# A change to a kernel

A Trainium2 kernel in raw Bass. Each change is traced through the code before it is run; then its result is given, and at the end why.

## The inputs

From the reference program:

~~~python
D_MODEL = 1024
BATCH = 1
SEQ = 512
DEPTH = 1
DEC_BATCH = 8
DEC_SEQ = 16
PAST_LEN = 256
CHUNK = 64
D_MIX = D_MODEL
D_CONV = D_MIX // 2
CONV_W = 3
N_HEADS = 8
HEAD_DIM = (D_MIX - D_CONV) // N_HEADS
N_KV_HEADS = 2
GROUP = N_HEADS // N_KV_HEADS
ROT_DIM = HEAD_DIM // 4
ROPE_THETA = 500000.0
N_IDX_HEADS = 8
IDX_DIM = 64
IDX_ROT_DIM = IDX_DIM // 4
TOP_K = 256
Q_BLOCK = 128
D_FF = 2816
EPS = 1e-6
SPLITS = (D_CONV, D_CONV, D_CONV,
          N_HEADS * HEAD_DIM, N_KV_HEADS * HEAD_DIM, N_KV_HEADS * HEAD_DIM,
          N_IDX_HEADS * IDX_DIM, IDX_DIM, N_IDX_HEADS)
D_IN = sum(SPLITS)
SPLIT_POINTS = tuple(int(s) for s in np.cumsum(SPLITS)[:-1])
kernel_name = 'hybrid_conv_dsa_macaron_stream_step'
_drawn_inputs = setup_inputs
def setup_inputs(seed: int = 0) -> dict:
    key = jax.random.key(seed)
    ks = jax.random.split(key, 24)
    f32 = jnp.float32
    nrm = lambda k, shape, s: jax.random.normal(k, shape, f32) * s
    gain = lambda k, n: 1.0 + nrm(k, (DEPTH, n), 0.02)
    return {
        'x_prompt': nrm(ks[0], (BATCH, SEQ, D_MODEL), 1.0),
        'x_sample': nrm(ks[1], (DEC_BATCH, DEC_SEQ, D_MODEL), 1.0),
        'cache_k': nrm(ks[2], (DEPTH, DEC_BATCH, PAST_LEN, N_KV_HEADS, HEAD_DIM), 1.0),
        'cache_v': nrm(ks[3], (DEPTH, DEC_BATCH, PAST_LEN, N_KV_HEADS, HEAD_DIM), 1.0),
        'cache_idx_k': nrm(ks[4], (DEPTH, DEC_BATCH, PAST_LEN, IDX_DIM), 1.0),
        'state_conv': nrm(ks[5], (DEPTH, DEC_BATCH, CONV_W - 1, D_CONV), 0.5),
        'ffn1_norm': gain(ks[6], D_MODEL),
        'ffn1_w_gate': nrm(ks[7], (DEPTH, D_MODEL, D_FF), D_MODEL ** -0.5),
        'ffn1_w_up': nrm(ks[8], (DEPTH, D_MODEL, D_FF), D_MODEL ** -0.5),
        'ffn1_w_down': nrm(ks[9], (DEPTH, D_FF, D_MODEL), D_FF ** -0.5),
        'mix_norm': gain(ks[10], D_MODEL),
        'w_in': nrm(ks[11], (DEPTH, D_MODEL, D_IN), D_MODEL ** -0.5),
        'conv_w': nrm(ks[12], (DEPTH, CONV_W, D_CONV), CONV_W ** -0.5),
        'q_norm': gain(ks[13], HEAD_DIM),
        'k_norm': gain(ks[14], HEAD_DIM),
        'idx_k_norm': gain(ks[15], IDX_DIM),
        'w_out': nrm(ks[16], (DEPTH, D_MIX, D_MODEL), D_MIX ** -0.5),
        'ffn2_norm': gain(ks[17], D_MODEL),
        'ffn2_w_gate': nrm(ks[18], (DEPTH, D_MODEL, D_FF), D_MODEL ** -0.5),
        'ffn2_w_up': nrm(ks[19], (DEPTH, D_MODEL, D_FF), D_MODEL ** -0.5),
        'ffn2_w_down': nrm(ks[20], (DEPTH, D_FF, D_MODEL), D_FF ** -0.5),
    }
def setup_inputs(seed=0):
    import zlib
    import numpy as np
    out = dict(_drawn_inputs(seed))
    spreads = {}
    factors = {'ffn1_norm': 3.549,
     'q_norm': 25.371,
     'k_norm': 8.607,
     'idx_k_norm': 3.037,
     'ffn2_norm': 8.0}
    for name, (base, spread) in spreads.items():
        noise = np.random.default_rng([zlib.crc32(name.encode()), seed]).standard_normal(out[name].shape)
        drawn = base * np.exp(spread * noise) if base else spread * noise
        out[name] = __import__('jax').numpy.asarray(drawn.astype(out[name].dtype))
    for name, factor in factors.items():
        out[name] = (out[name] * factor).astype(out[name].dtype)
    return out
~~~

## The kernel

This version passes the check below. Parts that the changes do not touch are left out, as marked.

~~~python
from contextlib import ExitStack
import numpy as np
import concourse.bass as bass
from concourse import mybir
F32 = mybir.dt.float32
F32R = mybir.dt.float32r
BF16 = mybir.dt.bfloat16
ALU = mybir.AluOpType
ACT = mybir.ActivationFunctionType
AX = mybir.AxisListType
P = 128
D = 1024
# ... lines 13 to 16 left out
TOK = SEQ + NB * NT
TT = TOK // P
HALF = TOK // 2
# ... lines 20 to 34 left out
PAIRS = (NF - PLAIN) // 2
SETS = 2 * PAIRS
TAIL = 16
REST_ORDER = ((0, 1, 2), (2, 0, 1))
REST, DSETS = 6, 8
DN = REST + DSETS
ALL_SETS = SETS + DSETS
# ... lines 42 to 51 left out
def trunk(nc, xt, gu1, dn1, gu2, dn2, wtok, wconv, wout, small, gains, kcache, vcache, ikcache,
          conv_past, tables, bf_tables, x_keep, y_out, k_out, v_out, ik_out, conv_out):
    with ExitStack() as ctx:
        def sb(name, shape, dt=F32):
            return ctx.enter_context(nc.sbuf_tensor(name, shape, dt))
        def sem(name):
            return ctx.enter_context(nc.semaphore(name))
        ps = ctx.enter_context(nc.psum_tensor("ps", [P, 8, 512], F32))
# ... lines 60 to 68 left out
        wh = sb("wh", [P, 2, 2048], F32R)
# ... lines 70 to 94 left out
        with ExitStack() as ffn_scope:
            fs = lambda name, shape, dt=F32: ffn_scope.enter_context(nc.sbuf_tensor(name, shape, dt))
# ... lines 97 to 100 left out
            with ExitStack() as quart_scope:
                quart_r = quart_scope.enter_context(nc.sbuf_tensor("quart_r", [P, 4, HALF], F32R))
            quart = fs("quart", [P, 4, HALF])
            snap = fs("snap", [P, 3, HALF])
# ... lines 105 to 123 left out
        rp = sb("rp", [P, 2, 512])
        conv_b0 = sb("conv_b", [P, TOK])
        conv_v, conv_b = (conv_v0, sqacc), (conv_b0, sq)
        conv_u = sb("conv_u", [P, 2 + SEQ + NB * (NT + 2)])
        conv_o = sb("conv_o", [P, 4, TOK])
        stat = sb("stat", [P, 3 * 40])
        head_ss = sb("head_ss", [P, 55])
        head_rs = sb("head_rs", [P, 55])
        wcols = sb("wcols", [P, NB])
        wfold = sb("wfold", [P, P])
        top8 = sb("top8", [P, 8])
        rinv = sb("rinv", [P, 8])
        qit = qit_k[:, 0:4 * SEQ].rearrange("p (j t) -> p j t", j=4)
        qit_s = qit_k[:, 4 * SEQ:].rearrange("p (b j t) -> p j b t", b=NB, j=4)
        qt = q_all[:, 0:4 * SEQ].rearrange("p (j t) -> p j t", j=4)
        qt_s = q_all[:, 4 * SEQ:].rearrange("p (b j t) -> p j b t", b=NB, j=4)
        kct = qit_k[:, 0:2048].rearrange("p (b s) -> p b s", b=NB)
        ikct = ikc_v[:, :].rearrange("p (b s) -> p b s", b=NB)
        vc = ikc_v[:, :].rearrange("p (b k d) -> p b k d", b=NB, k=2)
        zq_flat = spare[:, 0:TT * 512]
        wt = zq_flat[:, 0:1024].rearrange("p (s n) -> p s n", s=2)
        late_rp = zq_flat[:, 1024:2048].rearrange("p (s n) -> p s n", s=2)
        att = zq_flat[:, 2048:2560]
        rot = [(sqacc if n < 2 else sq)[:, 320 * (n % 2):320 * (n % 2) + 320] for n in range(4)]
        score_at = {1: 0, 2: 256, 3: 640, 4: 1152}
        width = {0: 128, 1: 256, 2: 384, 3: 512, 4: SD}
        scores = {t: score[:, a:a + width[t] + (PAD if t == 4 else 0)] for t, a in score_at.items()}
        mask_at = {0: 0, 1: 128, 2: 384, 3: 768, 4: 1280}
        masks = {t: mask[:, a:a + width[t]] for t, a in mask_at.items()}
        x_in = [sem(f"x_in{i}") for i in range(len(X_PARTS))]
        consts_in = sem("consts_in")
        ones_set = sem("ones_set")
        small_in = sem("small_in")
        raw_in = [sem("raw_in0"), sem("raw_in1")]
        part_in = [sem(f"part_in{i}") for i in range(4)]
        part_hi = sem("part_hi")
        quarter_lo = sem("quarter_lo")
        part_lo = sem("part_lo")
        quarter_hi = sem("quarter_hi")
        hi_ready = sem("hi_ready")
        lo_ready = sem("lo_ready")
        unit_done = sem("unit_done")
        down_done = sem("down_done")
        prod_done = sem("prod_done")
        snap_ready = sem("snap_ready")
        sum_ready = sem("sum_ready")
        set_hi = sem("set_hi")
        set_lo = sem("set_lo")
        out_ready = sem("out_ready")
        quart_tanh = sem("quart_tanh")
        gated = sem("gated")
        pair_hid = sem("pair_hid")
        xn_ready = sem("xn_ready")
        xt_ready = sem("xt_ready")
        xo_hi = sem("xo_hi")
        xo_lo = sem("xo_lo")
        x_kept = sem("x_kept")
        x_back = [sem("x_back0"), sem("x_back1")]
        xh_ready = sem("xh_ready")
        xl_ready = sem("xl_ready")
        sq_ready = sem("sq_ready")
        sq_added = sem("sq_added")
        colsum_done = sem("colsum_done")
        var_ready = sem("var_ready")
        rstd_ready = sem("rstd_ready")
        diag_ready = sem("diag_ready")
        bcast_done = sem("bcast_done")
        rbc_ready = sem("rbc_ready")
        glu_g_ready = sem("glu_g_ready")
        glu_free = sem("glu_free")
        tanh_ready = sem("tanh_ready")
        glu_m_ready = sem("glu_m_ready")
        hid_ready = sem("hid_ready")
# ... lines 197 to 203 stand in the diff
        proj_job = sem("proj_job")
        proj_evac = sem("proj_evac")
        bank_full = {b: sem(f"bank{b}_full") for b in range(4, 8)}
        bank_free = {b: sem(f"bank{b}_free") for b in range(4, 8)}
        ikc_in = sem("ikc_in")
        kc_in = sem("kc_in")
        vc_in = sem("vc_in")
        dchain = sem("vector_chain")
        pchain = sem("gpsimd_chain")
        ki_ss_ready = sem("ki_ss_ready")
        k_ss_ready = sem("k_ss_ready")
        q_ss_ready = sem("q_ss_ready")
        head_rs_ready = sem("head_rs_ready")
        q_squared = sem("q_squared")
        ki_ready = sem("ki_ready")
        qi_ready = sem("qi_ready")
        k_ready = sem("k_ready")
        q_ready = sem("q_ready")
        wfold_ready = sem("wfold_ready")
        relu_used = sem("relu_used")
        dec_relu_used = sem("dec_relu_used")
        score_fill = sem("score_fill")
        mask0_ready = sem("mask0_ready")
        mask_ready = sem("mask_ready")
        conv_done = sem("conv_done")
        cvh_ready = sem("cvh_ready")
        cvl_ready = sem("cvl_ready")
        max_ready = sem("max_ready")
        p_ready = sem("p_ready")
        p_sample_ready = sem("p_sample_ready")
        pv_done = sem("pv_done")
        att_h_ready = sem("att_h_ready")
        kv_stored = sem("kv_stored")
        y_stored = sem("y_stored")
        bank_use, uses = {}, {b: 0 for b in range(4, 8)}
        def place(job, bank):
            bank_use[job] = (bank, uses[bank])
            uses[bank] += 1
        WITHOUT_PART = (12, 20, 28, 36)
        DOT_TILES = (3, 2)
        ATT_TILES = (3, 4, 2, 1, 0)
        ITEMS = [(t, n) for t in ATT_TILES for n in range(8)]
        for n, job in enumerate(["tki0", "tki1", "tqi0", "tqi1", "tqi2", "tqi3", "tqi4"]):
            place(job, 4 + n % 2)
        place("wcol", 6)
        for n, (t, h) in enumerate([(t, h) for t in DOT_TILES for h in range(8)]):
            place(("dot", t, h), 4 + n % 2)
        for b in range(NB):
            place(("dot", 4, b), 4 + b % 3)
        place("decsum", 7)
        for h in range(8):
            place(("dot", 1, h), 4 + h % 2)
        for n, job in enumerate(["tk0", "tk1", "tq0", "tq1", "tq2", "tq3", "tq4"]):
            place(job, 4 + n % 2)
        for n, item in enumerate(ITEMS):
            if n % 8 == 4 and n > 8 and ITEMS[n - 5][0] != 4:
                place(("att", ITEMS[n - 5][0]), 4)
            place(("logit", n), 4 + n % 2)
            place(("turn", n), 6)
            if item[1] == 7:
                place(("pv", item[0]), 7)
        place(("att", ATT_TILES[-1]), 6)
        def parts_by(n):
            if n < 10:
                return min(4 * (n + 1), 32)
            return 32 + n - 9 - sum(m <= n for m in WITHOUT_PART)
        def jobs_by(n):
            parts = parts_by(n)
            return 8 + parts // 8 if parts <= 32 else 12 + (parts - 32) // 4
        def item_of(job):
            return next(n for n in range(len(ITEMS)) if jobs_by(n) > job)
        PROJ_SPLITS = {0: U_CONV + 5, item_of(9): U_OUT}
        QUARTERS = {14 + q: (U_OUT + 1, q) for q in range(4)}
# ... lines 277 to 330 left out
        def operand(i, part, phase=0):
            if 1 <= i <= 3 or phase != 1 and i < 5:
                return xs[:, i, part, :].rearrange("p (c t) -> p c t", c=4)
            if phase == 0:
                side = part if i == 5 else 1 - part
                return xr[:, 4 * (i - 5):4 * (i - 4), HALF * side:HALF * (side + 1)]
            block = (xh, xl)[phase - 1]
            if i == 4:
                return quart_r[:, :, :] if part else block[:, 0:4, HALF:TOK]
# ... lines 340 to 342 left out
            return {0: block[:, 0:4, 0:HALF], 5: block[:, 4:8, HALF:TOK], 6: block[:, 4:8, 0:HALF]}[i]
        def operand_no(k, phase, i):
            return 21 * k + 7 * phase + OPERAND_ORDER[phase].index(i) + 1
        def hid_quadrant(phase, i, j):
            blocks = hid[:, 8 * (phase - 1) * TOK:8 * phase * TOK].rearrange("p (c t) -> p c t", c=8)
            return blocks[:, 4 * i:4 * (i + 1), HALF * j:HALF * (j + 1)]
# ... lines 349 to 354 left out
        def quadrant(i, j):
            return x[:, 4 * i:4 * (i + 1), HALF * j:HALF * (j + 1)]
# ... lines 357 to 376 left out
        def wait_chunk(eng, k, c):
            if c % 2:
                eng.wait_ge(set_added, DSETS * k + 4 + c // 2 + 1)
            else:
                eng.wait_ge(out_ready, 3 * (ALL_SETS * k + SETS + 4 + c // 2) + 3)
# ... lines 382 to 387 left out
        def _(sp):
# ... lines 389 to 392 left out
            def ffn(k, gu, dn, kept):
# ... lines 394 to 412 left out
                sp.wait_ge(set_lo, 3 * ALL_SETS * k + 3)
# ... lines 414 to 451 left out
            sp.dma_start(y_out[:, C - 1, HALF:TOK], x[:, C - 1, HALF:TOK]).then_inc(y_stored, 16)
            wait_chunk(sp, 1, C - 1)
            sp.dma_start(y_out[:, C - 1, 0:HALF], x[:, C - 1, 0:HALF]).then_inc(y_stored, 16)
# ... lines 455 to 457 left out
        def _(pe):
# ... lines 459 to 462 left out
            def token_halves(banks, ah, al, bh, bl, first, last):
                outs = [ps[:, b, 0:HALF] for b in banks]
                cols = [slice(0, HALF), slice(HALF, TOK)]
# ... lines 466 to 489 left out
            def first_part_of(c):
                ah, al, outs = weight(wh, 0, c), weight(wl, 0, c), [ps[:, b, 0:HALF] for b in range(2)]
                cols = [slice(0, HALF), slice(HALF, TOK)]
# ... lines 493 to 511 left out
            def product(slot, i, fresh, acc, last=True, phase=0):
                out, ah, al = ps[:, 4 * slot + acc, 0:HALF], wh_flat, wl_flat
# ... lines 514 to 518 left out
            def set_unit(k, p, slot, first=False):
                g = ALL_SETS * k + 2 * p + slot
# ... lines 521 to 529 left out
                product(slot, 0, True, 0, last=False).then_inc(prod_done, 1)
                if first:
                    pe.wait_ge(xo_lo, 21 * k + 2)
                product(slot, 1, True, 1).then_inc(prod_done, 1)
                pe.wait_ge(set_lo, 3 * g + 2)
                pe.wait_ge(snap_ready, 3 * g + 1)
                if first:
                    pe.wait_ge(xo_lo, 21 * k + 3)
                product(slot, 2, False, 0, last=False).then_inc(prod_done, 1)
                if first:
                    pe.wait_ge(xo_lo, 21 * k + 4)
                product(slot, 3, True, 2, last=False).then_inc(prod_done, 1)
                pe.wait_ge(lo_ready, U + 1)
                pe.wait_ge(snap_ready, 3 * g + 2)
                if first:
                    pe.wait_ge(xo_lo, 21 * k + 5)
                product(slot, 4, False, 0, last=False).then_inc(prod_done, 1)
                pe.wait_ge(set_lo, 3 * g + 3)
                pe.wait_ge(snap_ready, 3 * g + 3)
                if first:
                    pe.wait_ge(xo_lo, 21 * k + 6)
                product(slot, 5, False, 2).then_inc(prod_done, 1)
                pe.wait_ge(out_ready, 3 * g + 2)
# ... lines 553 to 555 left out
            def down_set(k, q):
                g, U, slot = ALL_SETS * k + SETS + q, U_FFN2 * k + GU + REST + q, q % 2
# ... lines 558 to 565 left out
                else:
                    pe.wait_ge(set_added, DSETS * k + q - 1)
                pe.wait_ge(set_lo, 3 * g + 1)
                wait_operand(0)
                product(slot, 0, True, 0, last=False, phase=phase).then_inc(prod_done, 1)
                wait_operand(1)
                product(slot, 1, True, 1, phase=phase).then_inc(prod_done, 1)
                pe.wait_ge(set_lo, 3 * g + 2)
                pe.wait_ge(snap_ready, 3 * g + 1)
                wait_operand(2)
                product(slot, 2, False, 0, last=False, phase=phase).then_inc(prod_done, 1)
# ... lines 577 to 579 left out
                product(slot, 3, True, 2, last=False, phase=phase).then_inc(prod_done, 1)
                pe.wait_ge(lo_ready, U + 1)
                pe.wait_ge(snap_ready, 3 * g + 2)
                wait_operand(4)
                product(slot, 4, False, 0, last=False, phase=phase).then_inc(prod_done, 1)
                pe.wait_ge(set_lo, 3 * g + 3)
                pe.wait_ge(snap_ready, 3 * g + 3)
                wait_operand(5)
                product(slot, 5, False, 2, phase=phase).then_inc(prod_done, 1)
                pe.wait_ge(out_ready, 3 * g + 2)
# ... lines 590 to 606 left out
            def ffn(k):
# ... lines 608 to 656 left out
                for q in range(DSETS):
# ... lines 658 to 796 left out
            for t in range(TT):
                pe.wait_ge(set_added, DSETS if TOK_BANKS[t] >= 4 else DSETS - 1)
# ... lines 799 to 802 left out
            pe.wait_ge(set_added, DSETS)
# ... lines 804 to 892 left out
        def _(act):
            def copy(out, in_, scale=1.0):
                return nc.scalar.activation(out, in_, ACT.Copy, scale=scale)
            def split_hi(U, k, slot, n):
                act.wait_ge(raw_in[slot], 16 * (k + slot))
                copy(wh[:, slot, 0:n], raw[:, slot, 0:n]).then_inc(hi_ready, 1)
            def operand_hi(stage, c):
                copy(xh[:, c, :], x[:, c, :], scale=gain(stage, c)).then_inc(xh_ready, 1)
# ... lines 901 to 907 left out
            def rstd_out(stage):
                act.wait_ge(bcast_done, stage + 1)
                copy(rbc[:, :], ps[:, 6:8, :].rearrange("p a b -> p (a b)")[:, 0:TOK]).then_inc(rbc_ready, 1)
# ... lines 911 to 913 left out
            def quarter_hi_of(U, q):
# ... lines 915 to 917 left out
                copy(quarter(wh, U, q), quarter(raw, U, q)).then_inc(quarter_hi if q < 3 else hi_ready, 1)
            def ffn(k):
# ... lines 920 to 922 left out
                for c in range(C):
# ... lines 924 to 934 left out
                    if k == 0 and c in (0, 1, 4, 5):
                        i = (0, 1, None, None, 2, 3)[c]
                        act.wait_ge(part_in[i], 16)
                        copy(first_part(wh, i), first_part(raw, i)).then_inc(part_hi if i < 3 else hi_ready, 1)
# ... lines 939 to 947 left out
                first = UF * k
                def plain_tanh(u):
                    act.wait_ge(glu_g_ready, PLAIN * k + u + 1)
                    nc.scalar.activation(glu_t[:, :], hid[:, (TAIL + u) * TOK:(TAIL + u + 1) * TOK], ACT.Tanh,
                                         scale=0.5).then_inc(tanh_ready, 1)
                def operand_out(i, sem_, count):
                    act.wait_ge(sem_, count)
                    copy(operand(i, 0), X_SOURCE[i]).then_inc(xo_hi, 1)
                def set_hi_of(p, slot, part):
                    g, h = ALL_SETS * k + 2 * p + slot, base // 2 + PLAIN // 2 + p
                    if part == 0:
                        act.wait_ge(raw_in[slot], 16 * (h + slot))
                    else:
                        act.wait_ge(sum_ready, 4 * g + (None, 3, 4, 2)[part])
                    copy(ring(wh_flat, part), set_source(slot, part))\
                        .then_inc(hi_ready if part == 3 else set_hi, 1)
                def snapshot(p, slot, i):
                    g = ALL_SETS * k + 2 * p + slot
                    act.wait_ge(prod_done, 6 * g + (1, 3, 4)[i])
                    if not (isinstance(g, int) and g == 0):
                        act.wait_ge(out_ready, 3 * g - (2, 0, 1)[i])
                    copy(snap[:, i, :], ps[:, 4 * slot + (0, 0, 2)[i], 0:HALF]).then_inc(snap_ready, 1)
                def quarter_tanh(p, i, block):
                    if i < 3:
                        act.wait_ge(out_ready, 3 * (ALL_SETS * k + 2 * p) + i + 1)
                        src = hid[:, bass.ds(block * TOK + (0, TOK + HALF, HALF)[i], HALF)]
                    else:
                        act.wait_ge(unit_done, first + PLAIN + 2 * p + 1)
                        src = ps[:, 0, 0:HALF]
                    nc.scalar.activation(quart[:, i, :], src, ACT.Tanh, scale=0.5).then_inc(quart_tanh, 1)
                def period(p, slot, block, ahead=True, early=False):
                    g = ALL_SETS * k + 2 * p + slot
                    gate = slot == 0
                    np_, ns = (p, 1) if gate else (p + 1, 0)
                    if not early:
                        snapshot(p, slot, 0)
                    if ahead:
                        act.wait_ge(prod_done, 6 * g + 2)
                        set_hi_of(np_, ns, 0)
                    else:
                        rest_hi(0)
                        act.wait_ge(prod_done, 6 * g + 2)
                        split_hi(None, (base + GU) // 2, 0, 1024)
                    if gate:
                        quarter_tanh(p, 0, block)
                    if not early:
                        snapshot(p, slot, 1)
                        snapshot(p, slot, 2)
                    if ahead:
                        act.wait_ge(prod_done, 6 * g + 4)
                        set_hi_of(np_, ns, 1)
                    if gate:
                        quarter_tanh(p, 1, block)
                    if ahead:
                        act.wait_ge(prod_done, 6 * g + 6)
                        set_hi_of(np_, ns, 2)
                    if gate:
                        quarter_tanh(p, 2, block)
                        quarter_tanh(p, 3, block)
                    act.wait_ge(unit_done, first + PLAIN + 2 * p + slot + 1)
                    if ahead:
                        set_hi_of(np_, ns, 3)
                    else:
                        split_hi(None, (base + GU) // 2, 1, 1024)
                def rest_hi(n):
                    copy(rest_operand(n, 0), rest_blocks(n)).then_inc(hh_ready, 1)
                def hid_operand_hi(phase, i):
                    copy(operand(i, 0, phase), H_SOURCE[phase][i]).then_inc(xo_hi, 1)
                def down_set_hi(q, part):
                    g, U, slot = ALL_SETS * k + SETS + q, base + GU + REST + q, q % 2
                    if part == 0:
                        act.wait_ge(raw_in[slot], 16 * (U // 2 + slot))
                    else:
# ... lines 1021 to 1036 stand in the diff
                        hid_operand_hi(2, 0)
                    if ahead:
                        act.wait_ge(prod_done, 6 * g + 2)
                        down_set_hi(q + 1, 0)
                    if q == 0:
                        act.wait_ge(xt_ready, 12 * k + 9)
# ... lines 1043 to 1054 stand in the diff
                    if q == 3:
                        hid_operand_hi(2, 3)
                    if k == 0 and q == 5:
                        act.wait_ge(xo_lo, operand_no(k, 2, 6))
                    if k == 0 and q > 4:
                        for c in (2 * q - 10, 2 * q - 9):
                            wait_chunk(act, 0, c)
                            operand_hi(1, c)
                            square(1, c)
                    if ahead:
                        act.wait_ge(prod_done, 6 * g + 6)
                        down_set_hi(q + 1, 2)
                    act.wait_ge(unit_done, first + GU + REST + q + 1)
                    if ahead:
                        down_set_hi(q + 1, 3)
                    elif k == 0:
                        mixer_hi(U_TOK + 1)
                act.wait_ge(unit_done, first + 1)
                split_hi(None, base // 2 + 1, 0, 2048)
                plain_tanh(0)
                operand_out(0, xn_ready, C * (k + 1))
                act.wait_ge(unit_done, first + 2)
                split_hi(None, base // 2 + 1, 1, 2048)
                plain_tanh(1)
                operand_out(1, xn_ready, C * (k + 1))
                operand_out(2, xt_ready, 12 * k + 2)
                operand_out(3, xt_ready, 12 * k + 2)
                act.wait_ge(unit_done, first + 3)
                set_hi_of(0, 0, 0)
                set_hi_of(0, 0, 1)
                operand_out(4, xt_ready, 12 * k + 4)
                plain_tanh(2)
                operand_out(5, xt_ready, 12 * k + 4)
                act.wait_ge(unit_done, first + 4)
                set_hi_of(0, 0, 3)
                snapshot(0, 0, 0)
                set_hi_of(0, 0, 2)
                snapshot(0, 0, 1)
                act.wait_ge(xo_lo, 21 * k + 6)
                operand_out(6, xt_ready, 12 * k + 3)
                snapshot(0, 0, 2)
                plain_tanh(3)
                period(0, 0, pair_block(0), early=True)
                period(0, 1, pair_block(0))
                with act.Fori(1, PAIRS - 1) as i:
                    for s in range(2):
                        period(i, s, 2 * (i - 1))
                period(PAIRS - 1, 0, pair_block(PAIRS - 1))
                period(PAIRS - 1, 1, pair_block(PAIRS - 1), ahead=False)
                for n in (1, 2):
                    rest_hi(n)
                hid_operand_hi(1, 1)
                act.wait_ge(xt_ready, 12 * k + 5)
                hid_operand_hi(1, 3)
                act.wait_ge(xt_ready, 12 * k + 6)
                hid_operand_hi(1, 2)
                for v in range(4):
                    act.wait_ge(unit_done, first + GU + v + 1)
                    split_hi(None, (base + GU + v + 2) // 2, v % 2, 1024)
                    if v == 0:
                        act.wait_ge(hl_ready, 3 * k + 1)
                        hid_operand_hi(1, 0)
                    if v == 1:
                        act.wait_ge(xt_ready, 12 * k + 8)
                        hid_operand_hi(1, 4)
                        act.wait_ge(hl_ready, 3 * k + 3)
                        hid_operand_hi(1, 5)
                        hid_operand_hi(1, 6)
                act.wait_ge(unit_done, first + GU + 5)
                for part in range(3):
                    down_set_hi(0, part)
                act.wait_ge(unit_done, first + GU + REST)
                down_set_hi(0, 3)
                for q in range(DSETS):
                    down_period(q)
            def tok_out(g, t):
# ... lines 1131 to 1135 left out
                for a, b, dst in pieces:
                    ins = copy(dst, p[:, a:b], scale=s)
                ins.then_inc(tok_evac, 1)
            def turned_out(job, dst, n, scale=1.0):
# ... lines 1140 to 1145 left out
                copy(dst, src, scale=scale).then_inc(bank_free[bank(job)], 1)
# ... lines 1147 to 1168 left out
            def weights_out(n):
# ... lines 1170 to 1174 left out
                copy(wt[:, n % 2, 0:width[t]], ps[:, 6, 0:width[t]]).then_inc(bank_free[6], 1)
            def conv_hi(i):
                act.wait_ge(conv_done, i + 1)
                copy(xh[:, i, :], conv_o[:, i, :]).then_inc(cvh_ready, 1)
            def attended_hi(i):
# ... lines 1180 to 1184 left out
                copy(attended(xh, t), turned_bank(t)).then_inc(att_h_ready, 1)
# ... lines 1186 to 1195 left out
            act.wait_ge(set_added, DSETS)
# ... lines 1197 to 1267 left out
        def _(dve):
# ... lines 1269 to 1289 left out
            def add_squares(stage, c):
# ... lines 1291 to 1293 left out
                dve.tensor_tensor(sqacc[:, :], sqacc[:, :], (sq, sq_odd)[c % 2][:, :], ALU.add)\
                    .then_inc(sq_added, 1)
            def mean_squares(stage):
                dve.wait_ge(colsum_done, stage + 1)
                dve.tensor_scalar(var[:, :], ps[:, 7, 0:TT], 1.0 / D, EPS, ALU.mult, ALU.add)\
# ... lines 1299 to 1307 left out
            def both(b):
                return ps[:, b:b + 2, 0:HALF]
            def halves(ap):
                return ap.rearrange("p (a b) -> p a b", a=2)
            def add_residual(c, b, scale):
                dve.scalar_tensor_tensor(out=halves(x[:, c, :]), in0=both(b), scalar=scale,
                                         in1=halves(x[:, c, :]), op0=ALU.mult, op1=ALU.add)\
                    .then_inc(rest_added, 1)
            def ffn(k):
# ... lines 1317 to 1352 left out
                def plain_hid(u):
                    e, h = PLAIN * k + u, hid[:, (TAIL + u) * TOK:(TAIL + u + 1) * TOK]
                    dve.wait_ge(tanh_ready, e + 1)
                    dve.scalar_tensor_tensor(out=h, in0=glu_t[:, :], scalar=1.0, in1=h,
                                             op0=ALU.add, op1=ALU.mult).then_inc(glu_m_ready, 1)
# ... lines 1358 to 1369 left out
                def set_rest(p, slot, part):
                    g = ALL_SETS * k + 2 * p + slot
# ... lines 1372 to 1378 left out
                def set_sums(p, slot):
                    g, h = ALL_SETS * k + 2 * p + slot, base // 2 + PLAIN // 2 + p
# ... lines 1381 to 1385 left out
                    dve.tensor_tensor(s1, a[2], a[3], ALU.add).then_inc(sum_ready, 1)
# ... lines 1387 to 1389 left out
                def set_last_sum(p, slot):
                    g, a = ALL_SETS * k + 2 * p + slot, raw[:, slot, Q4:2 * Q4]
# ... lines 1392 to 1394 left out
                def hid_at(block, i):
                    return hid[:, bass.ds(block * TOK + (0, TOK + HALF, HALF, TOK)[i], HALF)]
                def out_of(p, slot, i, block):
                    g = ALL_SETS * k + 2 * p + slot
                    dve.wait_ge(prod_done, 6 * g + (2, 5, 6)[i])
                    dve.wait_ge(snap_ready, 3 * g + (1, 3, 2)[i])
                    if slot:
                        dve.wait_ge(gated, 4 * (PAIRS * k + p) + i + 1)
                    dve.tensor_tensor(quart[:, i, :] if slot else hid_at(block, i),
                                      ps[:, 4 * slot + (1, 0, 2)[i], 0:HALF], snap[:, (0, 2, 1)[i], :], ALU.add)\
                        .then_inc(out_ready, 1)
                def gate_or_mul(p, slot, i, block):
                    g, h = ALL_SETS * k + 2 * p + slot, hid_at(block, i)
                    fourth = ps[:, 4 * slot, 0:HALF]
                    if i == 3:
                        dve.wait_ge(unit_done, first + PLAIN + 2 * p + slot + 1)
                    else:
                        dve.wait_ge(out_ready, 3 * g + i + 1)
                    if slot == 0:
                        dve.wait_ge(quart_tanh, 4 * (PAIRS * k + p) + i + 1)
                        dve.scalar_tensor_tensor(out=h, in0=quart[:, i, :], scalar=1.0,
                                                 in1=fourth if i == 3 else h, op0=ALU.add, op1=ALU.mult)\
# ... lines 1417 to 1421 left out
                def period(p, slot, block, ahead=True, early=False, second=False):
                    np_, ns = (p, 1) if slot == 0 else (p + 1, 0)
                    if ahead and not early:
                        set_sums(np_, ns)
                    out_of(p, slot, 0, block)
                    if early:
                        out_of(p, slot, 1, block)
                    if ahead:
                        set_rest(np_, ns, 0)
                    if early:
                        set_sums(np_, ns)
                    if ahead:
                        set_last_sum(np_, ns)
                    else:
                        rest_lo(0)
                        split_lo(base + GU + 1, 0, 1024)
                    gate_or_mul(p, slot, 0, block)
                    if early:
                        out_of(p, slot, 2, block)
                    if second:
                        out_of(p, slot, 1, block)
                    if ahead:
                        set_rest(np_, ns, 1)
                    if not early and not second:
                        out_of(p, slot, 1, block)
                    if not early:
                        out_of(p, slot, 2, block)
                    gate_or_mul(p, slot, 1, block)
                    if ahead:
                        set_rest(np_, ns, 2)
                    gate_or_mul(p, slot, 2, block)
                    gate_or_mul(p, slot, 3, block)
                    if second:
                        plain_hid(3)
                    if ahead:
                        set_rest(np_, ns, 3)
                    else:
                        split_lo(base + GU + 2, 1, 1024)
                def rest_lo(n):
                    dve.wait_ge(hh_ready, 3 * k + n + 1)
                    dve.tensor_tensor(rest_operand(n, 1), rest_blocks(n), rest_operand(n, 0).bitcast(F32),
                                      ALU.subtract).then_inc(hl_ready, 1)
                def hid_operand_lo(phase, i):
                    dve.wait_ge(xo_hi, operand_no(k, phase, i))
                    dve.tensor_tensor(operand(i, 1, phase), H_SOURCE[phase][i],
                                      operand(i, 0, phase).bitcast(F32), ALU.subtract).then_inc(xo_lo, 1)
                def down_set_lo(q, part):
                    g, slot = ALL_SETS * k + SETS + q, q % 2
                    if part == 3:
                        dve.wait_ge(hi_ready, base + GU + REST + q + 1)
                    else:
                        dve.wait_ge(set_hi, 3 * g + part + 1)
                    dve.tensor_tensor(ring(wl_flat, part), set_source(slot, part),
                                      ring(wh_flat, part).bitcast(F32), ALU.subtract)\
                        .then_inc(lo_ready if part == 3 else set_lo, 1)
                def down_sums(q):
                    g, U, slot = ALL_SETS * k + SETS + q, base + GU + REST + q, q % 2
                    a = [raw[:, slot, Q4 * n:Q4 * (n + 1)] for n in range(4)]
                    s2, s1 = sums[:, 0:Q4], sums[:, Q4:2 * Q4]
                    dve.wait_ge(raw_in[slot], 16 * (U // 2 + slot))
                    dve.wait_ge(set_lo, 3 * g - 1)
                    dve.tensor_tensor(s1, a[2], a[3], ALU.add).then_inc(sum_ready, 1)
                    dve.tensor_tensor(a[2], a[0], a[2], ALU.subtract).then_inc(sum_ready, 1)
                    dve.wait_ge(sum_ready, 4 * g + 1)
                    dve.tensor_tensor(s2, s1, a[0], ALU.subtract).then_inc(sum_ready, 1)
                def down_last_sum(q):
                    g, a = ALL_SETS * k + SETS + q, raw[:, q % 2, Q4:2 * Q4]
                    dve.wait_ge(set_lo, 3 * g + 1)
                    dve.wait_ge(sum_ready, 4 * g + 3)
                    dve.tensor_tensor(a, a, sums[:, 0:Q4], ALU.subtract).then_inc(sum_ready, 1)
                def x_part_of(q, i):
                    c, half = 2 * (q % 4) + (0, 1, 0, 1)[i], (0, 1, 1, 0)[i]
                    return x[:, c, HALF * half:HALF * (half + 1)]
                def wait_x_added(q):
                    if q < 4:
# ... lines 1497 to 1513 stand in the diff
                    dve.scalar_tensor_tensor(out=x_part_of(q, i), in0=ps[:, 4 * (q % 2) + (1, 0, 2, 0)[i], 0:HALF],
                                             scalar=0.25, in1=x_part_of(q, i), op0=ALU.mult, op1=ALU.add)\
# ... lines 1516 to 1532 stand in the diff
                        dve.wait_ge(xo_lo, operand_no(k, 2, 0))
# ... lines 1534 to 1545 stand in the diff
                        hid_operand_lo(2, 2)
                    if ahead:
                        down_set_lo(q + 1, 1)
                    elif k == 0:
                        mixer_lo(U_TOK)
                    if q == 2:
                        dve.wait_ge(xt_ready, 12 * k + 11)
                        dve.wait_ge(xo_lo, operand_no(k, 2, 4))
                        token_sum(H_SOURCE[2][6], hid_quadrant(2, 1, 0), H_SOURCE[2][2])
                    if q == 3:
                        hid_operand_lo(2, 3)
                    add_bank(q, 2)
                    if k == 0 and q in (5, 6):
                        for c in (2 * q - 10, 2 * q - 9):
                            operand_lo(1, c)
                            if c:
                                add_squares(1, c)
                    if ahead:
                        down_set_lo(q + 1, 2)
                    add_bank(q, 3)
                    if ahead:
                        down_set_lo(q + 1, 3)
                    elif k == 0:
                        mixer_lo(U_TOK + 1)
                if k:
                    dve.wait_ge(x_kept, 16 * C)
                for c in range(4):
                    normalised(c)
                plain_out(0, 0)
                split_lo(base + 3, 0, 2048)
                plain_hid(0)
                for c in range(4, C):
                    normalised(c)
                operand_rest(0)
                plain_out(1, 1)
                split_lo(base + 4, 1, 2048)
                plain_hid(1)
                token_sum(X_SOURCE[3], quadrant(0, 1), quadrant(0, 0))
                dve.wait_ge(xt_ready, 12 * k + 1)
                dve.wait_ge(xn_ready, C * (k + 1))
                token_sum(X_SOURCE[2], quadrant(1, 1), X_SOURCE[3])
                operand_rest(1)
                dve.wait_ge(xt_ready, 12 * k + 2)
                dve.wait_ge(xo_lo, 21 * k + 2)
                token_sum(quadrant(1, 0), quadrant(1, 0), X_SOURCE[2])
                dve.wait_ge(xt_ready, 12 * k + 3)
                operand_rest(2)
                operand_rest(3)
                token_sum(X_SOURCE[4], quadrant(1, 1), quadrant(0, 1))
                set_sums(0, 0)
                plain_out(2, 0)
                set_rest(0, 0, 0)
                set_last_sum(0, 0)
                set_rest(0, 0, 1)
                dve.wait_ge(xt_ready, 12 * k + 4)
                operand_rest(4)
                plain_hid(2)
                set_rest(0, 0, 3)
                operand_rest(5)
                plain_out(3, 1)
                set_rest(0, 0, 2)
                operand_rest(6)
                period(0, 0, pair_block(0), early=True)
                period(0, 1, pair_block(0), second=True)
                with dve.Fori(1, PAIRS - 1) as i:
                    for s in range(2):
                        period(i, s, 2 * (i - 1))
                period(PAIRS - 1, 0, pair_block(PAIRS - 1))
                period(PAIRS - 1, 1, pair_block(PAIRS - 1), ahead=False)
                def add_rest(half, j):
                    dve.wait_ge(x_back[half], 64 * (k + 1))
                    if j < 3:
                        dve.wait_ge(down_done, 3 * (2 * k + half) + j + 1)
# ... lines 1619 to 1627 left out
                hid_operand_lo(1, 1)
# ... lines 1629 to 1634 left out
                for i in (3, 2, 0):
                    hid_operand_lo(1, i)
# ... lines 1637 to 1639 left out
                for i in (4, 5, 6):
                    hid_operand_lo(1, i)
# ... lines 1642 to 1647 left out
                down_set_lo(0, 0)
                down_last_sum(0)
                down_set_lo(0, 1)
                add_rest(1, 0)
                add_rest(1, 1)
                down_set_lo(0, 2)
                add_rest(1, 2)
                add_rest(1, 3)
                down_set_lo(0, 3)
                for q in range(DSETS):
                    down_period(q)
            def rotate(z, n, ready):
# ... lines 1660 to 1668 left out
                ins = dve.tensor_tensor(x2, c, d, ALU.add)
# ... lines 1670 to 1673 left out
            def squares_of(z, n, at, t0, tn):
# ... lines 1675 to 1677 left out
                link(dve.tensor_reduce(ss.rearrange("p (t n) -> p t n", t=tn), s, AX.X, ALU.add))
            def sum_squares(t):
                ss = head_ss[:, 3 * TT + 8 * t:3 * TT + 8 * (t + 1)].unsqueeze(1)
                dve.wait_ge(q_squared, 1)
                link(dve.tensor_reduce(ss, q_all[:, 512 * t:512 * (t + 1)]
                                       .rearrange("p (t n d) -> p t n d", t=1, n=8), AX.X, ALU.add))
            def mean_of_squares(n, at, ss_ready):
                ss = head_ss[:, at:at + TT * n]
                dve.tensor_scalar(ss, ss, 1.0 / HD, EPS, ALU.mult, ALU.add).then_inc(ss_ready, 1)
# ... lines 1687 to 1694 left out
            def add_head(t, h):
# ... lines 1696 to 1701 left out
                else:
                    dve.wait_ge(relu_used, n)
                    ins = dve.scalar_tensor_tensor(out=s, in0=r, scalar=w, in1=s, op0=ALU.mult, op1=ALU.add)
# ... lines 1705 to 1717 left out
            def proj_out(b):
                dve.wait_ge(proj_job, b + 1)
                src = both(2 * (b % 2))
                if b >= NPROJ:
                    c = (b - NPROJ) % NOUT
                    dve.scalar_tensor_tensor(out=halves(x[:, c, :]), in0=src, scalar=1.0,
                                             in1=halves(x[:, c, :]), op0=ALU.mult, op1=ALU.add)\
# ... lines 1725 to 1745 left out
            def masked_min(n):
# ... lines 1747 to 1757 left out
                dve.tensor_tensor_reduce(weights(n)[:, 0:width[t]], negated, masks[t], 1.0, BIG,
                                         ALU.add, ALU.min, low).then_inc(bank_free[bank(job)], 1)
# ... lines 1760 to 1785 left out
            link(dve.tensor_scalar(qgain[:, :], sm[:, 36:37], sm[:, 37:38], sm[:, 38:39], ALU.mult, ALU.add))
# ... lines 1787 to 1844 left out
            dve.tensor_tensor(scores[4][:, PAST:SD], ps[:, 7, PAST:SD], other_b, ALU.add)\
# ... lines 1846 to 1912 left out
        def _(pool):
# ... lines 1914 to 1929 left out
            pool.wait_ge(set_added, DSETS)
# ... lines 1931 to 1939 left out
            def conv(i):
# ... lines 1941 to 1948 left out
                for j in range(3):
# ... lines 1950 to 1954 left out
                    if j:
                        link(pool.tensor_tensor(conv_o[:, i, :], conv_o[:, i, :], v[:, :], ALU.add))
# ... lines 1957 to 1986 left out
def lay_out(i):
    a = {k: np.asarray(v) for k, v in i.items()}
    x_all = np.concatenate([a["x_prompt"].reshape(SEQ, D), a["x_sample"].reshape(NB * NT, D)])
    def gate_up(g, u):
# ... lines 1991 to 1993 left out
        return np.concatenate([plain, sets.transpose(3, 0, 2, 4, 1, 5).reshape(SETS, P, 2 * C * P)])
# ... lines 1995 to 2056 left out
~~~

## The check

Each version is built for the chip and then run in the instruction-level simulator with its race detector on. The run must end, and the outputs must be finite and agree with the reference within bounds. A version can fail by a data race, a semaphore race, a deadlock, NaN or inf, wrong values, a read of memory that it has not written, or a refusal by the build. The simulator fills memory that was never written with NaN and refuses most reads of bytes that still belong to an earlier tile.

## Change 1, to the kernel above

~~~diff
--- before.py
+++ after.py
@@ -197,7 +197,6 @@
         hh_ready = sem("hh_ready")
         hl_ready = sem("hl_ready")
         rest_added = sem("rest_added")
-        snap_added = sem("snap_added")
         set_added = sem("set_added")
         tok_job = sem("tok_job")
         tok_evac = sem("tok_evac")
@@ -1021,16 +1020,10 @@
                         act.wait_ge(sum_ready, 4 * g + (None, 3, 4, 2)[part])
                     copy(ring(wh_flat, part), set_source(slot, part))\
                         .then_inc(hi_ready if part == 3 else set_hi, 1)
-                def down_snapshot(q, i):
-                    g = ALL_SETS * k + SETS + q
-                    act.wait_ge(prod_done, 6 * g + (1, 3, 4)[i])
-                    act.wait_ge(out_ready, 3 * g - (2, 0, 1)[i])
-                    copy(snap[:, i, :], ps[:, 4 * (q % 2) + (0, 0, 2)[i], 0:HALF]).then_inc(snap_ready, 1)
                 def down_period(q):
                     g, ahead = ALL_SETS * k + SETS + q, q + 1 < DSETS
                     if q == 4:
                         hid_operand_hi(2, 5)
-                    down_snapshot(q, 0)
                     if q == 4:
                         hid_operand_hi(2, 6)
                     if q == 0:
@@ -1043,12 +1036,12 @@
                         hid_operand_hi(2, 4)
                     if q == 3:
                         hid_operand_hi(2, 1)
-                    down_snapshot(q, 1)
                     if q == 3:
                         act.wait_ge(xt_ready, 12 * k + 12)
+                        act.wait_ge(prod_done, 6 * g + 3)
                         hid_operand_hi(2, 2)
-                    down_snapshot(q, 2)
                     if ahead:
+                        act.wait_ge(prod_done, 6 * g + 4)
                         down_set_hi(q + 1, 1)
                     elif k == 0:
                         mixer_hi(U_TOK)
@@ -1497,17 +1490,18 @@
                         dve.wait_ge(rest_added, C * k + 2 * q + 2)
                     else:
                         dve.wait_ge(set_added, DSETS * k + q - 3)
-                def add_snap(q, i):
-                    dve.wait_ge(snap_ready, 3 * (ALL_SETS * k + SETS + q) + (1, 3, 2)[i])
+                def add_early(q, i):
+                    g, n = ALL_SETS * k + SETS + q, (0, 2, 1)[i]
+                    dve.wait_ge(prod_done, 6 * g + (1, 3, 4)[n])
                     wait_x_added(q)
-                    dve.scalar_tensor_tensor(out=x_part_of(q, i), in0=snap[:, (0, 2, 1)[i], :], scalar=0.25,
-                                             in1=x_part_of(q, i), op0=ALU.mult, op1=ALU.add)\
-                        .then_inc(snap_added, 1)
+                    dve.scalar_tensor_tensor(out=x_part_of(q, i), in0=ps[:, 4 * (q % 2) + (0, 0, 2)[n], 0:HALF],
+                                             scalar=0.25, in1=x_part_of(q, i), op0=ALU.mult, op1=ALU.add)\
+                        .then_inc(snap_ready, 1)
                 def add_bank(q, i):
                     g = ALL_SETS * k + SETS + q
                     if i < 3:
                         dve.wait_ge(prod_done, 6 * g + (2, 5, 6)[i])
-                        dve.wait_ge(snap_added, 3 * (DSETS * k + q) + (1, 3, 2)[i])
+                        dve.wait_ge(snap_ready, 3 * g + (1, 3, 2)[i])
                     else:
                         dve.wait_ge(unit_done, first + GU + REST + q + 1)
                         wait_x_added(q)
@@ -1516,17 +1510,21 @@
                         .then_inc(set_added if i == 3 else out_ready, 1)
                 def down_period(q):
                     ahead = q + 1 < DSETS
+                    add_early(q, 0)
                     if ahead:
                         down_sums(q + 1)
-                    add_snap(q, 0)
                     add_bank(q, 0)
                     if q == 4:
                         hid_operand_lo(2, 5)
-                        hid_operand_lo(2, 6)
                     if q == 0:
                         hid_operand_lo(2, 0)
-                    if ahead and q != 4:
+                    add_early(q, 2)
+                    if ahead:
                         down_set_lo(q + 1, 0)
+                    if q == 4:
+                        hid_operand_lo(2, 6)
+                    add_early(q, 1)
+                    if ahead:
                         down_last_sum(q + 1)
                     if q == 1:
                         dve.wait_ge(xt_ready, 12 * k + 10)
@@ -1534,12 +1532,7 @@
                         token_sum(H_SOURCE[2][2], hid_quadrant(2, 1, 1), H_SOURCE[2][3])
                     if q == 3:
                         hid_operand_lo(2, 1)
-                    add_snap(q, 2)
-                    add_snap(q, 1)
                     add_bank(q, 1)
-                    if q == 4:
-                        down_set_lo(q + 1, 0)
-                        down_last_sum(q + 1)
                     if q == 0:
                         hid_operand_lo(2, 4)
                     if q == 3:
~~~

### Trace

1. The hunks, in order.
 - The semaphore `snap_added` goes.
 - ACT loses `down_snapshot`. Each call was a wait on `prod_done`, a wait on `out_ready`, a copy PSUM→`snap` and a `snap_ready` increment. Its three calls in ACT's `down_period` go too.
 - ACT gains `prod_done >= 6g+3` before `hid_operand_hi(2, 2)` at q=3, and `prod_done >= 6g+4` inside `if ahead:` before `down_set_hi(q + 1, 1)`.
 - DVE's `add_snap` becomes `add_early`. It reads banks 4·(q%2)+{0,0,2} directly, adds into `x`, and increments `snap_ready`.
 - `add_bank` waits on `snap_ready` in place of `snap_added`.
 - DVE's `down_period` is reordered: early 0, sums, bank 0, early 2, `down_set_lo` part 0, early 1, last sum, later bank 1. At q=4 the deferred pair returns to its normal place.

2. Does the early add take the right partial sum? The old snapshots n=0,1,2 read banks 0,0,2 after products 0, 2, 3. `n = (0, 2, 1)[i]` gives i=0: bank 0 at 6g+1; i=2: n=1, bank 0 at 6g+3; i=1: n=2, bank 2 at 6g+4. The old `add_snap` used `snap[:, (0, 2, 1)[i], :]` for the same `x_part_of(q, i)`, so values and scale 0.25 agree. A VectorE instruction with one PSUM input and one SBUF input is legal; the Trainium skill allows at most one tensor input from PSUM.

3. Can PE overwrite a bank while DVE reads it?
 - Product 2 (acc 0) waits for `snap_ready, 3 * g + 1`, which early 0 supplies.
 - Product 4 (acc 0) waits for 3g+2, from early 2.
 - Product 5 (acc 2) waits for 3g+3, from early 1.
 - While early 0 reads acc 0, PE writes acc 1. While early 2 reads acc 0, PE writes acc 2. While early 1 reads acc 2, PE writes acc 0.
 These are separate banks, and each return is closed by a printed wait.

4. Do the counts in `add_bank` fit? The issue order is early 0, 2, 1. `(1, 3, 2)[i]` makes bank 0 wait for 3g+1, bank 1 for 3g+3 (early 1 is third) and bank 2 for 3g+2. So each read-modify-write of an `x` part follows its early add by a semaphore.
 Across sets, q and q-4 share parts, and `set_added >= DSETS*k+q-3` covers set q-4. For q<4, `rest_added` covers it.

5. `snap_ready` now has two incrementing engines. Is that a semaphore race? For the last gate/up set, DVE's `out_of` with i=1 waits for 3g+3, the full ACT count, before `down_period(0)`; DVE's first increment therefore comes after all of ACT's.
 Going into k=1, ACT's `snapshot(0, 0, 0)` waits for `prod_done` of a product PE issues long after it waited for 3g+3 of q=7. The phases are ordered both ways.

6. Is there a cycle?
 - q=0: early 0 needs product 0; early 2 needs product 2, whose remaining waits (`set_lo` 3g+2, operand 2) were served before the loop. Early 1 needs product 3.
 - `down_set_lo(1, 0)` needs ACT's `down_set_hi(1, 0)`, which needs 6g+2 and the raw data. Product 2 waits on none of these.
 - q=4: operands 0 to 4 of phase 2 are made by the end of q=3. ACT issues hi 5 and 6 at the top of q=4, and DVE makes lo 5 before early 2 and lo 6 before early 1. Of the operands, products 5 and 6 need only these.
 - q=7: no sums; early and bank adds alternate with PE.
 The two or three lines before product 3 are left out. On the printed lines no loop of waits appears.

7. Now the waits removed with `down_snapshot` on ACT: 6g+1, 6g+3, 6g+4 and the `out_ready` ones. The `out_ready` waits protected `snap`, no longer written here. For the others, what came after them?
 - Start of period: `hid_operand_hi(2, 6)` at q=4 and `hid_operand_hi(2, 0)` at q=0 lost 6g+1. ACT had already waited on `unit_done` of the previous unit, so earlier readers of those operands are finished.
 - q=3: `hid_operand_hi(2, 1)` overwrites `xs` slot 1, read by product 1; 6g+2 before `down_set_hi(q + 1, 0)` covers it. Slot 2 gets the new 6g+3. Slot 3 follows the 6g+4 in the `ahead` branch.
 - `down_set_hi(q + 1, 1)` gets 6g+4, for q=0..6.
 - q=7: `ahead` is `q + 1 < DSETS`, 8 < 8, false. The 6g+2 wait is skipped, and so is the new 6g+4, because both are inside `if ahead:`. With k=0 the branch taken is `elif k == 0: mixer_hi(U_TOK)`.

8. What has ACT waited for at that call? Before the change, `down_snapshot(7, 0..2)` ran first, unconditionally, so products 0 to 3 of q=7 were complete. After it, nothing in q=7 stands before `mixer_hi(U_TOK)`: the q==0, 3, 4 branches are not taken and the `q > 4` block comes later. The last PE wait is `unit_done, first + GU + REST + q + 1` at q=6, the set before.

9. Does `mixer_hi(U_TOK)` touch what PE is reading? Its body is left out. `wh` is `[P, 2, 2048]`, and the products read `wh_flat`. The four-part ring follows the frees: part 0 after 6g+2, part 1 after 6g+4, part 2 after 6g+6, part 3 after `unit_done`. So slot 0 is parts 0 and 1, free exactly at 6g+4, the count that the removed `down_snapshot(7, 2)` gave. The companion `mixer_hi(U_TOK + 1)` sits right after the explicit `unit_done` wait, when the other half is free; this suggests that the caller supplies the wait.
 Could the raw data's arrival order it? `raw` slot 0 is released once set q=6 has been split, which happens before q=7's products, so a `raw_in` wait does not imply them.
 DVE's `mixer_lo(U_TOK)` follows `add_bank(7, 1)`, hence 6g+5, but ACT does not wait for that. ACT can write the next weights into `wh` while PE loads q=7's weights from the same bytes.

10. The riskiest places weighed: PSUM reads, counts and semaphore handover close on printed waits. The `wh` write at q=7, k=0 has lost its only visible order against products 0 to 3. The reservation is that the body of `mixer_hi` could hold its own `prod_done` wait. The forecast is a data race in SBUF between ACT's write of the mixer weights and PE's reads; wrong values would only follow after it.

Verdict before the run: it fails with a data race (chance of passing: 12 in 100).

### Result

The version failed with a data race.

~~~text
RaceCondition: Single-core race (core 0)
WRITE(wh) without proper synchronization with prior op READ(wh) which is PE instruction #2797, but this WRITE is only synchronized with PE instructions through #2795.
Prior Instruction I-2163 :  PE Matmult out=[dt.float32@ps_set+2048:[[4096, 128], [1, 320]]] in=[dt.float32r@xs_set+1280:[[12800, 128], [1, 320]], dt.float32r@wh_set:[[4096, 128], [1, 128]]] start_tensor_calc=False stop_tensor_calc=False tile_size=(128, 128) tile_position=(0, 0) 
Current Instruction I-6755 : ACT Activation wait:S[raw_in0]>=288 out=[dt.float32r@wh_set:[[4096, 128], [1, 1680]]] in=[dt.float32@raw_set:[[4096, 128], [1, 1680]], 0, 1, 0] func=ActivationFunctionType.Copy  update:S[hi_ready]++1
~~~

## Trying a fix

Steps 8 and 9 found it. The WRITE(wh), waiting only on `raw_in0` >= 288 and raising `hi_ready`, is `mixer_hi(U_TOK)`. PE #2797 fills bank 4 from `wh` columns 0 to 127 and `xs` slot 0: product 0, q=7. ACT's synchronization reaches only #2795; it needs `prod_done` 6g+4.

~~~diff
--- before.py
+++ after.py
@@ -1045,4 +1045,5 @@
                         down_set_hi(q + 1, 1)
                     elif k == 0:
+                        act.wait_ge(prod_done, 6 * g + 4)
                         mixer_hi(U_TOK)
                     if q == 3:
~~~

The wait restores the count that `down_snapshot(7, 2)` gave before the 1680-column write, so products 0 to 3 have finished with slot 0 of `wh`. No cycle should follow: at q=7 the PE needs early 0 from DVE and weights already split, nothing from the mixer. `mixer_lo(U_TOK)` already follows 6g+5. The remaining risk is a second fault hidden by this one, in the shared `snap_ready` or the reordered operands at q=4. Chance of passing: 87 in 100.

The patched version passed the check.

The run confirms that with `prod_done` 6g+4 ahead of `mixer_hi(U_TOK)` no race is left in the simulator; the patched version was not run on a chip. The patch cures the fault. It holds that copy, and the ACT work issued behind it, until products 0 to 3 are done, and keeps the rest of the change. That products 1 to 3 need the wait too rests on `ring`, which is left out. `mixer_hi(U_TOK + 1)` already follows `unit_done`.

## Why change 1 failed

A rewrite of `wh` by ACT has to come after the products that read those bytes. The rule comes from the message and from the code's own waits, 6g+2 and 6g+4 before parts 0 and 1. Before the change `down_snapshot(q, 2)` kept it on every trip, outside any branch. A chip could be harmed too: the Trainium skill's architecture page calls unsynchronised concurrent access a real hazard.

The trace in hindsight. Steps 7 and 8 decided it, and both hold: `8 < 8` is false, so the new wait is skipped with its branch.

Recounted: `raw` has 4096 columns in two slots, and a slot holds four quarters of `Q4`, so a quarter is 512. Products 0 to 3 take four such weights, 2048 columns, so 6g+4 frees slot 0 if `ring`, which is left out, lays parts 0 and 1 there. The 1680 columns of the copy pass 1536, so under that layout they reach the fourth weight.

Step 9 rested on the left-out body of `mixer_hi`, and step 10 kept that doubt open. The message settles it: the write itself waits on the raw data, and all of ACT's waits together order it only after PE #2795. Step 6 also left unseen lines before product 3. The patched version keeps the early adds, the `snap_ready` handover and the moved q=4 work, and the simulator found no fault in them together.

To carry over. When a removed block ran on every trip and its waits are put back by hand, check the last trip: a wait restored inside `if ahead:` does not guard the write in the `elif` branch.
